# A change to a kernel

A Trainium2 kernel in raw Bass. Each change is traced through the code before it is run; then its result is given, and at the end why.

## The inputs

From the reference program:

~~~python
D_MODEL = 1024
BATCH = 1
SEQ = 512
DEPTH = 1
ATTN_WIDTH = D_MODEL // 2
ATTN_HEAD_DIM = 64
ATTN_QK_DIM = ATTN_HEAD_DIM // 2
ATTN_HEADS = ATTN_WIDTH // ATTN_HEAD_DIM
POOL_WIDTH = D_MODEL // 4
POOL_WINDOWS = (2, 4, 8, 16)
POOL_GROUPS = len(POOL_WINDOWS)
POOL_GROUP_DIM = POOL_WIDTH // POOL_GROUPS
CONV_WIDTH = D_MODEL // 4
CONV_GROUPS = 4
CONV_K = 3
MIX_WIDTH = ATTN_WIDTH + POOL_WIDTH + CONV_WIDTH
IN_WIDTH = 3 * ATTN_WIDTH + POOL_WIDTH + 3 * CONV_WIDTH
D_FF = ((8 * D_MODEL // 3 + 255) // 256) * 256
Q_BLOCK = 128
EPS = 1e-6
HEAD_DIM = 64
NA_HEADS = 8
NB_HEADS = 8
NB_KV_HEADS = 2
GRID_W = 64
NA_KH_MAX = 8
NA_KW = 16
WIN = 128
BLOCK = 128
ROPE_THETA = 10000.0
D_FF_2 = 2816
WIDTH_A = NA_HEADS * HEAD_DIM
WIDTH_BQ = NB_HEADS * HEAD_DIM
WIDTH_BKV = NB_KV_HEADS * HEAD_DIM
D_IN = 3 * WIDTH_A + WIDTH_BQ + 2 * WIDTH_BKV + 2 * D_MODEL
_drawn_inputs = setup_inputs
def setup_inputs(seed=0):
    out = dict(first_inputs(seed))
    for name, value in second_inputs(seed + 1).items():
        if name != "x":
            out[name + "_2"] = value
    return out
def setup_inputs(seed=0):
    import zlib
    import numpy as np
    out = dict(_drawn_inputs(seed))
    spreads = {}
    factors = {'lambda_q1': 8.0,
     'lambda_k1': 8.0,
     'lambda_q2': 5.505,
     'lambda_k2': 8.0,
     'ffn1_norm_2': 6.576,
     'mix_norm_2': 8.0,
     'na_rpb_2': 8.0,
     'sink_logit_2': 8.0,
     'ffn2_norm_2': 19.583,
     'final_norm_2': 7.539}
    for name, (base, spread) in spreads.items():
        noise = np.random.default_rng([zlib.crc32(name.encode()), seed]).standard_normal(out[name].shape)
        drawn = base * np.exp(spread * noise) if base else spread * noise
        out[name] = __import__('jax').numpy.asarray(drawn.astype(out[name].dtype))
    for name, factor in factors.items():
        out[name] = (out[name] * factor).astype(out[name].dtype)
    return out
~~~

## The kernel

This version passes the check below. Parts that the changes do not touch are left out, as marked.

~~~python
from contextlib import ExitStack, contextmanager
import concourse.bass as bass
import numpy as np
from concourse import mybir
P = 128
T = 512
D = 1024
KD = D // P
TT = T // P
FF = 2816
KF = FF // P
HALF = KF // 2
H = 8
DQ1 = 32
DH = 64
GRID = 64
NEAR_ROWS, NEAR_COLS = 8, 16
DR = 2 * NEAR_ROWS - 1
DC = 2 * NEAR_COLS - 1
WIN = 128
EPS = 1e-6
# ... lines 22 to 37 left out
SH1, SC1, GT1, SH2, SC2, GT2 = (KD * j for j in range(6))
N_MOD = 6 * KD
# ... lines 40 to 72 left out
def repeat(eng, times, slopes):
    before = [(c, c.n, s) for c, s in slopes]
    with eng.Fori(0, times) as i:
        for c, _, s in before:
            c.i, c.slope = i, s
        yield i
    for c, n, s in before:
        assert c.n - n == s, (c.n - n, s)
        c.n, c.i = n + s * times, None
def program(nc, ins, out):
    ctx = ExitStack()
    with ctx:
        def sem(name):
            return ctx.enter_context(nc.semaphore(name))
        BASE = 16512
        END = nc.sbuf_usable_end
        area = {"at": BASE}
        def place(name, shape, dt=F32, at=None):
            size = int(np.prod(shape[1:])) * BYTES
            size += -size % 32
            where = area["at"] if at is None else at
            if at is None:
                area["at"] += size
                assert area["at"] <= END, (name, area["at"], END)
            return nc.alloc_sbuf_tensor_at(name, list(shape), dt, offset=where)
        def region(start, limit, items):
            at, got = start, []
            for name, shape, dt in items:
                size = int(np.prod(shape[1:])) * BYTES
                got.append(place(name, shape, dt, at))
                at += size + (-size % 32)
# ... lines 104 to 111 stand in the diff
        w_lo = place("w_lo", [P, 2, HALF * P], F32R)
        ident = place("ident", [P, P])
        turn_m = place("turn_m", [P, P])
        rows = place("rows", [P, P])
        vcol = place("vcol", [P, P])
        modc = place("modc", [P, N_MOD])
        scale1 = place("scale1", [P, KD])
        scale2 = place("scale2", [P, KD])
        gff = place("gff", [P, KD])
        cact = place("cact", [P, KD])
        small = place("small", [P, 32])
# ... lines 123 to 128 left out
        acc = place("acc", [P, 2, T])
        sq = place("sq", [P, 2, 2, T])
        rs = place("rs", [P, T])
        rs_half = place("rs_half", [P, T])
        rs_fin = place("rs_fin", [P, T])
        OVER = area["at"]
        BIG_SIZE = 2 * KF * T * BYTES
        BIG = END - BIG_SIZE
        BIG -= BIG % 32
# ... lines 138 to 153 stand in the diff
            ("v1_lo", [P, TT, T], F32R), ("wt_hi", [P, 2, TT, 2 * P], F32R),
            ("wt_lo", [P, 2, TT, 2 * P], F32R), ("o1", [P, 4, T], F32), ("p1", [P, 3, 2, T], F32),
            ("alibi", [P, 2, 2 * T - P], F32), ("dist", [P, 2 * T - P], F32)])
        y_side = place("y_side", [P, 4, T], F32, at1)
        assert at1 + 4 * T * BYTES <= BIG_END
        (pool_u, pool_s, pool_d, conv_c, conv_u, wpool_bd), _ = region(OVER, BIG, [
            ("pool_u", [P, T + 16], F32), ("pool_s", [P, 2, T + 16], F32), ("pool_d", [P, T], F32),
            ("conv_c", [P, 2, T], F32), ("conv_u", [P, 2, T + 2], F32), ("wpool_bd", [P, 2, P], F32)])
# ... lines 162 to 168 left out
        (qa, ka, va_hi, va_lo, qb, vb_hi, vb_lo, near, wt2_hi, wt2_lo, za, p2), _ = region(BIG2, END, [
            ("qa", [P, 4, T], F32), ("ka", [P, 4, T], F32), ("va_hi", [P, TT, T], F32R),
            ("va_lo", [P, TT, T], F32R), ("qb", [P, 4, T], F32), ("vb_hi", [P, TT, P], F32R),
            ("vb_lo", [P, TT, P], F32R), ("near", [P, 2, DR - 1, GRID], F32),
            ("wt2_hi", [P, 2, TT, 2 * P], F32R), ("wt2_lo", [P, 2, TT, 2 * P], F32R),
            ("za", [P, KD, T], F32), ("p2", [P, 3, T], F32)])
# ... lines 175 to 181 left out
        (t_sa, t_sb, t_m), _ = region(WT_AT + 2 * size4 + KD * T * BYTES, END, [
            (n, [P, T], F32) for n in ("t_sa", "t_sb", "t_m")])
        o_tok = place("o_tok", [P, TT, D], at=BIG)
        psum = ctx.enter_context(nc.psum_tensor("psum", [P, 8, T], F32))
        n_rpb = ins["rpb"].shape[0]
        rpb_rows = nc.dram_tensor("rpb_rows", (GRID, n_rpb), F32, kind="Internal").ap()
        S_V, S_Q0, S_MIX1 = 0, 4, 6
        S_OUT1 = 20
        S_GU = [28, 88, 198]
        S_DN = [72, 132, 242]
# ... lines 192 to 198 stand in the diff
            return HALF if any(a <= s < a + 2 * KD for a in S_DN) else KD
        def pieces_of(s):
# ... lines 201 to 207 stand in the diff
        rows_landed, x_landed, const_landed = sem("rows_landed"), sem("x_landed"), sem("const_landed")
        lam_landed, dist_landed, table_landed = sem("lam_landed"), sem("dist_landed"), sem("table_landed")
        rpb_copied = sem("rpb_copied")
# ... lines 211 to 217 stand in the diff
        lam_exp, lam_prod = sem("lam_exp"), sem("lam_prod")
        cact_set, x_rms, xn_set, mod_set, x_root = sem("cact_set"), sem("x_rms"), sem("xn_set"), sem("mod_set"), sem("x_root")
        h_high, h_ready = sem("h_high"), sem("h_ready")
        v_high = sem("v_high")
        alibi_set, expd, combined, wt_high = sem("alibi_set"), sem("expd"), sem("combined"), sem("wt_high")
        pads_set, pooled, conv_ready, conved, wpool_set = sem("pads_set"), sem("pooled"), sem("conv_ready"), sem("conved"), sem("wpool_set")
        side_set, o_squared, sub_scaled, y_set = sem("side_set"), sem("o_squared"), sem("sub_scaled"), sem("y_set")
        squared, summed, acc_clear = sem("squared"), sem("summed"), sem("acc_clear")
        cols_set, scale_set, root2 = sem("cols_set"), sem("scale_set"), sem("root2")
        scaled_x = sem("scaled_x")
        gate_scaled, gate_act, hid_set, hid_high, hid_ready = (sem(n) for n in (
            "gate_scaled", "gate_act", "hid_set", "hid_high", "hid_ready"))
        x_new = sem("x_new")
        roped, y2_high = sem("roped"), sem("y2_high")
# ... lines 232 to 240 left out
        bank, before, full, free_at = {}, {}, {}, {}
        last_turn, n_full, n_free = {}, [0] * 8, [0] * 8
        def plan(name, b, complete=None, read=None):
            if complete is None:
                n_full[b] += 1
                complete = (filled[b], n_full[b])
            if read is None:
                n_free[b] += 1
                read = (emptied[b], n_free[b])
            bank[name], before[name], full[name], free_at[name] = b, last_turn.get(b), complete, read
            last_turn[b] = name
        def plan_slab(name, b, s, read=None):
            plan(name, b, (w_used, s + 1), read)
        plan("vectors", 7)
        for k in range(KD):
# ... lines 256 to 264 stand in the diff
        plan_slab(("slab", S_Q0 + 1), 6, S_Q0 + 1)
        for u in range(UN1):
            for m in range(2):
# ... lines 268 to 279 stand in the diff
            plan(("sum", name), 6)
            if two:
                plan(("scale", name), 7)
                plan(("scale2", name), 6, read=(scale_set, nth))
            else:
                plan(("scale", name), 7, read=(scale_set, nth))
        def plan_ffn(f):
            for n in range(KF):
# ... lines 288 to 293 stand in the diff
        for n in range(KD):
            plan_slab(("out1", n), 4 + n % 2, S_OUT1 + n, (x_new, NEW_X["out1"] + n + 1))
        plan_scale("ffn0", 1)
# ... lines 297 to 327 left out
        def along(value, n, i=None, step=1):
# ... lines 329 to 332 left out
        N_CONSTS = 7
# ... lines 334 to 344 left out
        def wait_filled(eng, name, n=None, i=None, step=1):
            key = name if n is None else (*name, n)
            s_, v = full[key]
            if i is not None:
                v = along(lambda m: full[(*name, m)][1], n, i, step)
            eng.wait_ge(s_, v)
            return bank[key]
        def wait_emptied(eng, name):
            eng.wait_ge(*free_at[name])
        block = ctx.enter_context(nc.Block())
        @block.tensor
        def _(pe):
            def bank_of(name):
                return bank[name]
            def take(name, n=None, i=None, step=1):
                key = name if n is None else (*name, n)
                if i is not None:
                    key = (*name, n)
                    assert before[key] == (*name, n - step)
                    pe.wait_ge(free_at[key][0], along(lambda m: free_at[(*name, m)][1], n - step, i, step))
                elif before[key] is not None:
                    pe.wait_ge(*free_at[before[key]])
                return bank[key]
# ... lines 368 to 386 left out
            pe.transpose(psum[:, 7, 0:N_ROWS], rows[0:N_ROWS, :], ident[0:N_ROWS, 0:N_ROWS]).then_inc(filled[7], 1)
            pe.wait_ge(x_landed, 16 * TT)
            for src, name in ((x_tok, "x"), (xn_tok, "xn")):
                for k in range(KD):
                    if name == "xn" and k == 0:
                        pe.wait_ge(xn_set, TT)
                    b = take((name, k))
                    for i in range(TT):
# ... lines 395 to 421 stand in the diff
                    b = take(("v1", i)) if s == S_V else i
                    for j in range(2):
                        k = 2 * (s - S_V) + j
# ... lines 425 to 429 left out
                last.then_inc(w_used, 1)
            def whole(name, s, xs=hs, ready=None):
# ... lines 432 to 434 left out
                last.then_inc(w_used, 1)
# ... lines 436 to 446 left out
            for t in range(UN1 + 4):
# ... lines 448 to 461 left out
                if 0 <= u < UN1:
# ... lines 463 to 466 left out
                    last.then_inc(filled[b], 1)
                if t >= 5 and t % 2:
# ... lines 469 to 475 left out
                    b = take(("o1", g))
                    for kt in range(TT):
# ... lines 478 to 483 stand in the diff
                    for c2, src in enumerate((pool_d, pool_t)):
                        b = take(("pool", c2))
                        pe.matmul(psum[:, b, :], wpool_bd[:, c2, :], src[:, :], start=True, stop=True)\
                          .then_inc(filled[b], 1)
            b = take("sub_sum")
            pe.wait_ge(consts_set, N_CONSTS)
            for c in range(4):
                pe.wait_ge(o_squared, c + 1)
                for i in range(TT):
# ... lines 493 to 498 stand in the diff
                for i in range(TT):
                    for j in range(2):
                        at = 8 * i + 2 * c + j
                        last = pe.matmul(psum[DH * j:DH * j + DH, b, P * i:P * i + P],
                                         rsub[:, at:at + 1].to_broadcast([P, DH]), ident[:, :], start=True, stop=True)
                last.then_inc(filled[b], 1)
            ys = YS
            def out_proj(key, s0, xs, js, ready):
                def two(n0, i=None):
                    for n in (n0, n0 + 1):
                        await_slab(s0 + n, i, 2)
                        b = take((key,), n, i, 2)
                        chunk(psum[:, b, :], s0 + n, js, xs, ready).then_inc(w_used, 1)
# ... lines 512 to 532 left out
            def ffn(f, between):
                s0 = S_GU[f]
                h0 = 8 * GEN[f"ffn{f}"]
                def pair(n, i=None):
                    for key, sl in (("gate", 0), ("up", 1)):
                        await_slab(s0 + 2 * n + sl, i, 2)
                        b = take((key, f), n, i)
                        chunk(psum[:, b, :], s0 + sl, range(KD), hs, (h_ready, h0)).then_inc(w_used, 1)
                        if n == 0 and sl == 0:
                            between()
                def down_pair(n0, i=None):
                    for n in (n0, n0 + 1):
                        for half in range(2):
                            s = S_DN[f] + 2 * n + half
                            await_slab(s, i, 4)
                            b = take(("down", f), n, i, 2) if half == 0 else bank_of(("down", f, n))
                            ks = range(HALF * half, HALF * half + HALF)
                            chunk(psum[:, b, :], s, range(HALF), [(hid_hi[:, k, :], hid_lo[:, k, :]) for k in ks],
                                  (hid_ready, KF * f + HALF * half), half == 0, half == 1).then_inc(w_used, 1)
                pair(0)
# ... lines 553 to 558 stand in the diff
            ffn(0, lambda: None)
            def scale_ffn1():
                token_sums("ffn1", "down0", 2)
                spread(("scale", "ffn1"), 8, 2)
                spread(("scale2", "ffn1"), 4, 3)
# ... lines 564 to 670 left out
            for i in range(TT):
                for half in range(2):
# ... lines 673 to 677 left out
                    last.then_inc(filled[b], 1)
        @block.sync
        def _(sp):
# ... lines 681 to 699 stand in the diff
            def load(s, src, j0=0, j1=KD, n=P):
                sp.dma_start(raw(s, j0, j1, n), src).then_inc(raw_landed[s % 2], 16)
            w1 = ins["w_in"][0].rearrange("(k p) n -> p k n", p=P)
# ... lines 703 to 711 left out
            def columns(s0, w):
                src = w.rearrange("(k p) n -> p k n", p=P)
# ... lines 714 to 717 left out
            def ffn(f, w_gate, w_up, w_down):
                gate, up = (w.rearrange("(k p) n -> p k n", p=P) for w in (w_gate, w_up))
                with repeat(sp, KF, []) as i:
                    for n, src in enumerate((gate, up)):
                        free(S_GU[f] + n, i, 2)
                        load(S_GU[f] + n, src[:, :, bass.ds(i * P, P)])
                down = w_down.rearrange("(k p) n -> p k n", p=P)
                with repeat(sp, KD, []) as i:
                    for n in range(2):
                        free(S_DN[f] + n, i, 2)
                        load(S_DN[f] + n, down[:, HALF * n:HALF * n + HALF, bass.ds(i * P, P)], 0, HALF)
# ... lines 729 to 763 left out
            for i in range(TT):
                for side in tok_set:
                    sp.wait_ge(side, i + 1)
                sp.dma_start(out[0, P * i:P * i + P, :], o_tok[:, i, :]).then_inc(out_landed, 16)
            sp.wait_ge(out_landed, 16 * TT)
        @block.scalar
        def _(act):
            act.dma_start(ident[:, :], ins["k_ident"]).then_inc(const_landed, 16)
            act.dma_start(turn_m[:, :], ins["k_turn"]).then_inc(const_landed, 16)
            for name, n in VECTORS:
                r = ROW_OF[name]
                act.dma_start(rows[r:r + n, :], ins[name]).then_inc(rows_landed, 16)
            for n, name in enumerate(("lambda_q1", "lambda_q2", "lambda_k1", "lambda_k2")):
# ... lines 777 to 783 stand in the diff
                act.wait_ge(raw_landed[s % 2], along(lambda m: landed_at[m], s, i, step))
                if s >= 2:
                    act.wait_ge(w_used, s - 1 if i is None else i * step + s - 1)
                n = tiles_of(s) * P
                act.activation(w_hi[:, s % 2, 0:n], w_raw[:, s % 2, 0:n], ACT.Identity).then_inc(w_high, 1)
            wait_emptied(act, "vectors")
            c0 = ROW_OF["c"]
            act.activation(cact[:, :], vcol[:, c0:c0 + KD], ACT.Silu).then_inc(cact_set, 1)
            act.wait_ge(x_landed, 16 * TT)
            for i in range(TT):
                if i:
                    act.wait_ge(x_rms, i)
                act.activation(junk[:, :], x_tok[:, i, :], ACT.Square, accum_out=rcol[:, i:i + 1]).then_inc(x_rms, 1)
            act.wait_ge(x_rms, TT)
            act.wait_ge(consts_set, N_CONSTS)
            act.activation(rcol[:, 4:8], rcol[:, 0:4], ACT.Sqrt, bias=eps, scale=1.0 / D).then_inc(x_root, 1)
            act.wait_ge(lam_prod, 1)
            act.activation(lamrow[:, 194:196], lamrow[:, 192:194], ACT.Exp).then_inc(lam_exp, 1)
# ... lines 802 to 813 stand in the diff
                               scale=scale1[:, k:k + 1]).then_inc(h_high, 1)
                if k == 0:
                    split_high(0)
            def alibi_table(h):
# ... lines 818 to 820 left out
                else:
                    act.wait_ge(dist_landed, 16)
# ... lines 823 to 917 left out
            def out_chunks(phase, s0, col=None):
                with repeat(act, KD // 2, []) as i:
                    for n in range(2):
# ... lines 921 to 923 left out
                        if col is not None:
                            next_h(n, i, 2, col_of(col, n, i, 2))
                        square(n, i)
            out_chunks("out1", S_OUT1)
            def root(name):
# ... lines 929 to 934 stand in the diff
                               scale=scale2[:, k:k + 1]).then_inc(h_high, 1)
            def ffn(f, between, down, last=False):
                s0 = S_GU[f]
                def pair(n, i=None):
                    split_high(s0 + 2 * n + 1, i, 2)
                    if n == 0:
                        between()
                    if f == 0:
                        b = wait_filled(act, ("gate", f), n, i)
                        act.activation(t_silu[:, :], psum[:, b, :], ACT.Silu).then_inc(gate_act, 1)
                    else:
                        v = KF * (f - 1) + n + 1
                        act.wait_ge(gate_scaled, v if i is None else i + v)
                        act.activation(t_silu[:, :], t_gate[:, :], ACT.Silu).then_inc(gate_act, 1)
                    split_high(s0 + 2 * n + 2, i, 2)
                    v = KF * f + n + 1
                    act.wait_ge(hid_set, v if i is None else i + v)
                    act.activation(hid_hi[:, slot_of(n, i), :], t_hid[:, :], ACT.Identity).then_inc(hid_high, 1)
                pair(0)
                with repeat(act, KF - 2, []) as i:
                    pair(1, i)
                pair(KF - 1)
                def down_pair(n0, i=None):
                    for n in (n0, n0 + 1):
                        s = S_DN[f] + 2 * n
                        wait_summed(f"down{f}", n, i, 2 if f == 0 else 1)
                        split_high(s + 1, i, 4)
                        if not (last and n == KD - 1):
                            split_high(s + 2, i, 4)
                        down(n, i)
                with repeat(act, KD // 2 - 1, []) as i:
                    down_pair(0, i)
                down_pair(KD - 2)
            def down0(n, i):
# ... lines 969 to 999 left out
            for t in range(UN2 + 5):
# ... lines 1001 to 1019 left out
                if t < UN2:
                    windowed, _, _, _, head, kts = unit2(t)
# ... lines 1022 to 1050 left out
        def _(dve):
            steps = Count()
            def done(ins_):
# ... lines 1054 to 1060 stand in the diff
            dve.tensor_copy(vcol[:, 0:N_ROWS], psum[:, b, 0:N_ROWS]).then_inc(emptied[b], 1)
            dve.wait_ge(lam_landed, 80)
            done(dve.tensor_tensor(lamrow[:, 128:192], lamrow[:, 0:64], lamrow[:, 64:128], ALU.mult))
            dve.tensor_reduce(lamrow[:, 192:194], lamrow[:, 128:192].rearrange("p (a d) -> p a d", a=2),
                              mybir.AxisListType.X, ALU.add).then_inc(lam_prod, 1)
            dve.tensor_scalar(neg_sink, sink, -1.0, None, ALU.mult).then_inc(lam_set, 1)
            dve.wait_ge(lam_exp, 1)
            dve.scalar_tensor_tensor(out=neg_lam, in0=lamrow[:, 195:196], scalar=-LAMBDA_INIT, in1=lamrow[:, 194:195],
                                     op0=ALU.add, op1=ALU.subtract).then_inc(lam_set, 1)
            dve.wait_ge(emptied[7], 1)
            s0 = ROW_OF["g_subln"]
            dve.tensor_scalar(sub8[:, :], vcol[:, s0:s0 + 4], 1.0 - LAMBDA_INIT, None, ALU.mult).then_inc(lam_set, 1)
            g0, f0 = ROW_OF["g_final"], ROW_OF["ffn1_norm_2"]
            dve.tensor_tensor(gff[:, :], vcol[:, g0:g0 + KD], vcol[:, f0:f0 + KD], ALU.mult).then_inc(lam_set, 1)
            dve.wait_ge(x_root, 1)
            done(dve.reciprocal(rcol[:, 8:12], rcol[:, 4:8]))
            for i in range(TT):
                dve.tensor_scalar(xn_tok[:, i, :], x_tok[:, i, :], rcol[:, 8 + i:9 + i], None, ALU.mult).then_inc(xn_set, 1)
# ... lines 1079 to 1090 stand in the diff
                dve.tensor_tensor(w_lo[:, s % 2, 0:n], w_raw[:, s % 2, 0:n], w_hi[:, s % 2, 0:n].bitcast(F32),
                                  ALU.subtract).then_inc(w_ready, 1)
# ... lines 1093 to 1099 stand in the diff
                                       ALU.mult, ALU.add))
                low(h_lo[:, k, :], hm[:, m, :], h_hi[:, k, :], k)
                if k == 0:
# ... lines 1103 to 1105 left out
            for i in range(TT):
                b = bank[("v1", i)]
                dve.wait_ge(v_high, i + 1)
                dve.tensor_tensor(v1_lo[:, i, :], psum[:, b, :], v1_hi[:, i, :].bitcast(F32), ALU.subtract)\
                   .then_inc(emptied[b], 1)
# ... lines 1111 to 1116 stand in the diff
                    j = t // 2 - 1
                    kind, c = KINDS1[j]
                    if kind == "xc":
# ... lines 1120 to 1122 left out
                        dve.tensor_tensor(conv_u[:, c, 1:T + 1], psum[:, b, :], conv_c[:, c, :], ALU.mult)\
                           .then_inc(emptied[b], 1)
                    elif kind == "bg":
                        dve.wait_ge(conved, c + 1)
                        b = wait_filled(dve, ("slab", S_MIX1 + j))
                        dve.tensor_tensor(y_side[:, 2 + c, :], psum[:, b, :], conv_c[:, c, :], ALU.mult)\
                           .then_inc(emptied[b], 1)
# ... lines 1130 to 1148 left out
                if 0 <= u < UN1:
# ... lines 1150 to 1155 left out
                    dve.scalar_tensor_tensor(out=p1[:, n, 0, :], in0=p1[:, n, 0, :], scalar=st[:, 4:5],
                                             in1=p1[:, n, 1, :], op0=ALU.mult, op1=ALU.add).then_inc(combined, 1)
                if t == UN1:
                    for n, c in enumerate((2, 3)):
                        low(h_lo[:, 4 + c, :], y_side[:, c, :], h_hi[:, 4 + c, :], 8 + n)
            for c in range(2):
# ... lines 1162 to 1167 stand in the diff
                dve.scalar_tensor_tensor(out=k1[:, c, :], in0=o1[:, c, :], scalar=sub8[:, c:c + 1], in1=psum[:, b, :],
                                         op0=ALU.mult, op1=ALU.mult).then_inc(y_set, 1)
                dve.wait_ge(y_set, c + 1)
# ... lines 1171 to 1173 left out
            def wait_new(phase, n, i, step):
                v = NEW_X[phase] + n + 1
                dve.wait_ge(x_new, v if i is None else i * step + v)
            def add_gated(name, phase, n, i, gt):
                b = wait_filled(dve, name, n, i, 2)
                at = slot_of(n, i, 2)
                dve.scalar_tensor_tensor(out=x[:, at, :], in0=psum[:, b:b + 1, :], scalar=modc[:, slot_of(gt + n, i, 2)],
                                         in1=x[:, at, :], op0=ALU.mult, op1=ALU.add).then_inc(x_new, 1)
                wait_new(phase, n, i, 2)
            def next_low(phase, gen, n, i, col):
# ... lines 1184 to 1186 left out
                dve.scalar_tensor_tensor(out=h_lo[:, at, :], in0=x[:, at, :], scalar=col, in1=h_hi[:, at, :].bitcast(F32),
                                         op0=ALU.mult, op1=ALU.subtract).then_inc(h_ready, 1)
# ... lines 1189 to 1192 left out
            def token_scale(name):
                wait_emptied(dve, ("sum", name))
                dve.reciprocal(rcol[:, 4:8], rcol[:, 0:4]).then_inc(cols_set, 1)
            def take_scale(name):
                b = wait_filled(dve, ("scale", name))
                dve.tensor_copy(rs[:, :], psum[:, b, :]).then_inc(scale_set, 1)
                dve.wait_ge(*free_at[("scale", name)])
# ... lines 1200 to 1205 stand in the diff
                dve.tensor_tensor(hm[:, k % 2, :], x[:, k, :], rs[:, :], ALU.mult).then_inc(scaled_x, 1)
                dve.wait_ge(scaled_x, k + 1)
                dve.wait_ge(h_high, 8 * GEN["ffn0"] + k + 1)
                done(dve.tensor_scalar(hm[:, k % 2, :], hm[:, k % 2, :], scale2[:, k:k + 1],
                                       modc[:, SH2 + k:SH2 + k + 1], ALU.mult, ALU.add))
                low(h_lo[:, k, :], hm[:, k % 2, :], h_hi[:, k, :], 8 * GEN["ffn0"] + k)
            def ffn(f, between, before_down, down, last=False):
                s0 = S_GU[f]
                def pair(n, i=None):
                    split_low(s0 + 2 * n + 1, i, 2)
                    if n == 0:
                        between()
                    if f:
                        b = wait_filled(dve, ("gate", f), n, i)
                        dve.tensor_tensor(t_gate[:, :], psum[:, b, :], rs[:, :], ALU.mult).then_inc(gate_scaled, 1)
                    split_low(s0 + 2 * n + 2, i, 2)
                    v = KF * f + n + 1
                    dve.wait_ge(gate_act, v if i is None else i + v)
                    b = wait_filled(dve, ("up", f), n, i)
                    dve.tensor_tensor(t_hid[:, :], psum[:, b, :], t_silu[:, :], ALU.mult).then_inc(hid_set, 1)
                    dve.wait_ge(hid_set, v if i is None else i + v)
                    dve.wait_ge(hid_high, v if i is None else i + v)
                    at = slot_of(n, i)
                    dve.tensor_tensor(hid_lo[:, at, :], t_hid[:, :], hid_hi[:, at, :].bitcast(F32), ALU.subtract)\
                       .then_inc(hid_ready, 1)
                pair(0)
                with repeat(dve, KF - 2, []) as i:
                    pair(1, i)
                pair(KF - 1)
                before_down()
                def down_pair(n0, i=None):
                    for n in (n0, n0 + 1):
                        s = S_DN[f] + 2 * n
                        split_low(s + 1, i, 4)
                        if not (last and n == KD - 1):
                            split_low(s + 2, i, 4)
                        down(n, i)
                with repeat(dve, KD // 2 - 1, []) as i:
                    down_pair(0, i)
                down_pair(KD - 2)
# ... lines 1246 to 1252 stand in the diff
                dve.wait_ge(cols_set, 2)
                done(dve.tensor_tensor(rcol[:, 12:16], ms2[:, :], rcol[:, 8:12], ALU.mult))
                dve.tensor_tensor(rcol[:, 12:16], rcol[:, 12:16], rcol[:, 8:12], ALU.mult).then_inc(root2, 1)
                dve.wait_ge(root2, 2)
                done(dve.reciprocal(rcol[:, 4:8], rcol[:, 0:4]))
                dve.tensor_tensor(rcol[:, 4:8], rcol[:, 4:8], rcol[:, 8:12], ALU.mult).then_inc(cols_set, 1)
                b = wait_filled(dve, ("scale", "ffn1"))
                dve.tensor_copy(rs_fin[:, :], psum[:, b, :]).then_inc(emptied[b], 1)
                b = wait_filled(dve, ("scale2", "ffn1"))
                dve.tensor_copy(rs[:, :], psum[:, b, :]).then_inc(scale_set, 1)
                dve.wait_ge(*free_at[("scale2", "ffn1")])
                done(dve.tensor_scalar(rs_half[:, :], rs[:, :], 0.5, None, ALU.mult))
            def final_norm():
                for k in range(KD):
                    last = dve.scalar_tensor_tensor(out=x[:, k, :], in0=x[:, k, :], scalar=vcol[:, g0 + k:g0 + k + 1],
# ... lines 1268 to 1295 left out
            for i in range(TT):
                last = dve.scalar_tensor_tensor(out=vb_lo[:, i, :], in0=psum[:, b, P * i:P * i + P],
# ... lines 1298 to 1322 left out
            for t in range(UN2 + 5):
                if t < UN2 and t % 4 == 0:
                    split_low(S_MIX2 + t // 4 + 1)
                if 4 <= t <= UN2 and t % 4 == 0:
# ... lines 1327 to 1331 left out
                    else:
                        dst = ka[:, j // 2, :] if j < 8 else za[:, j - 8, :]
# ... lines 1334 to 1415 left out
        def _(pool):
            steps = Count()
            def done(ins_):
# ... lines 1419 to 1424 stand in the diff
            for g in range(4):
                r = DH * (g % 2)
                pool.dma_start(wpool_bd[r:r + DH, g // 2, r:r + DH], ins["w_pool"][0, g]).then_inc(wpool_landed, 16)
            done(pool.memset(pool_u[:, :], 0.0))
# ... lines 1429 to 1431 left out
            pool.memset(small[:, 24:25], 0.0).then_inc(wpool_set, 1)
# ... lines 1433 to 1436 left out
            for c, dst in enumerate((pool_d, pool_t)):
# ... lines 1438 to 1444 left out
                for half in range(2):
                    r = slice(DH * half, DH * half + DH)
# ... lines 1447 to 1452 stand in the diff
                taps = [vcol[:, w0 + 2 * j + c:w0 + 2 * j + c + 1] for j in range(3)]
                done(pool.tensor_scalar(conv_c[:, c, :], conv_u[:, c, 0:T], taps[0], None, ALU.mult))
                for j in (1, 2):
                    done(pool.tensor_scalar(pool_s[:, 0, 0:T], conv_u[:, c, j:T + j], taps[j], None, ALU.mult))
                    last = pool.tensor_tensor(conv_c[:, c, :], conv_c[:, c, :], pool_s[:, 0, 0:T], ALU.add)
# ... lines 1458 to 1461 left out
            def sums(phase, clear, kinds=1):
                if clear:
                    wait_filled(pool, ("sum", clear))
                    done(pool.memset(acc[:, 0:kinds, :], 0.0))
                else:
                    pool.memset(acc[:, 0:kinds, :], 0.0).then_inc(summed, SUM0)
                    pool.wait_ge(summed, SUM0)
                with repeat(pool, KD // 2, []) as i:
                    for n in range(2):
                        for m in range(kinds):
                            v = SQUARES[phase] + kinds * n + m + 1
# ... lines 1473 to 1479 stand in the diff
                pool.dma_start(dst[:, :], ins[name]).then_inc(table_landed, 16)
            sums("down1", "ffn1")
            pool.wait_ge(x_new, NEW_X["down1"] + KD)
            pool.dma_start(cos_sb[:, :], ins["k_cos"]).then_inc(table_landed, 16)
            def near_load(h):
                for odd in range(2):
                    at = PAD + h * DR * DC + (1 - odd) * DC + NEAR_COLS - 1
                    src = bass.AP(tensor=rpb_rows.tensor, offset=at, ap=[[n_rpb - 1, GRID], [DC, DR - 1], [1, GRID]])
                    pool.dma_start(near[GRID * odd:GRID * odd + GRID, h % 2, :, :], src).then_inc(near_landed[h % 2], 16)
# ... lines 1489 to 1501 left out
def kernel(**inputs):
# ... lines 1503 to 1516 left out
    ins = {k[3:]: nc.dram_tensor(k, v.shape, mybir.dt.from_np(v.dtype), kind="ExternalInput").ap()
# ... lines 1518 to 1522 left out
~~~

## The check

Each version is built for the chip and then run in the instruction-level simulator with its race detector on. The run must end, and the outputs must be finite and agree with the reference within bounds. A version can fail by a data race, a semaphore race, a deadlock, NaN or inf, wrong values, a read of memory that it has not written, or a refusal by the build. The simulator fills memory that was never written with NaN and refuses most reads of bytes that still belong to an earlier tile.

## Change 1, to the kernel above

~~~diff
--- before.py
+++ after.py
@@ -104,8 +104,10 @@
                 assert at <= limit, (name, at, limit)
             return got, at
         x = place("x_res", [P, KD, T])
+        x_tok = place("x_tok", [P, TT, D], at=area["at"])
         o_scaled = place("o_scaled", [P, KD, T], at=area["at"])
         h_hi = place("h_hi", [P, KD, T], F32R)
+        xn_tok = place("xn_tok", [P, TT, D], at=area["at"])
         h_lo = place("h_lo", [P, KD, T], F32R)
         w_raw = place("w_raw", [P, 2, HALF * P])
         w_hi = place("w_hi", [P, 2, HALF * P], F32R)
@@ -138,16 +140,16 @@
         BIG_END = BIG + BIG_SIZE
         eps = small[:, 0:1]
         mean_d = small[:, 1:2]
-        one = small[0:1, 2:3]
+        one_col = small[:, 2:3]
         neg_lam = small[:, 3:4]
         sink = small[:, 4:12]
         neg_sink = small[:, 14:22]
         mean_h = small[:, 12:14]
         (hid_hi, hid_lo), _ = region(BIG, BIG_END, [("hid_hi", [P, KF, T], F32R), ("hid_lo", [P, KF, T], F32R)])
         (t_gate, t_silu, t_hid), _ = region(OVER, BIG, [(n, [P, T], F32) for n in ("t_gate", "t_silu", "t_hid")])
-        (x_tok, xn_tok, xn_t, mod_row), at0 = region(BIG, BIG_END, [
-            ("x_tok", [P, TT, D], F32), ("xn_tok", [P, TT, D], F32), ("xn_t", [P, KD, T], F32),
-            ("mod_row", [1, N_MOD * P], F32)])
+        (xn_t, ada_w), _ = region(BIG, BIG_END, [("xn_t", [P, KD, T], F32), ("ada_w", [P, 4, KD * T], F32)])
+        ada_row = sq[:, :, :, :].rearrange("p a b t -> p a (b t)")
+        mod_acc = acc[:, :, :].rearrange("p a t -> p (a t)")
         (junk, hm), _ = region(OVER, BIG, [("junk", [P, D], F32), ("hm", [P, 2, T], F32)])
         (q1, k1, v1_hi, v1_lo, wt_hi, wt_lo, o1, p1, alibi, dist), at1 = region(BIG, BIG_END, [
             ("q1", [P, 4, T], F32), ("k1", [P, 4, T], F32), ("v1_hi", [P, TT, T], F32R),
@@ -192,7 +194,7 @@
         S_PROJ2, S_QB, S_MIX2 = 148, 154, 158
         S_MERGE, S_OUT2 = 174, 190
         N_SLABS = 258
-        N_ADA = N_MOD
+        MOD_STEP = {10: GT1 // KD, 22: SH2 // KD}
         UN1, UN2 = 32, 64
         N_MIX1 = S_OUT1 - S_MIX1
         def tiles_of(s):
@@ -201,7 +203,7 @@
             if S_QB <= s < S_QB + 4:
                 return 2
             return 3 if S_MERGE <= s < S_OUT2 and s % 2 else 1
-        landed_at, total = [], [N_ADA // 2 * 16] * 2
+        landed_at, total = [], [0, 0]
         for s_ in range(N_SLABS):
             total[s_ % 2] += 16 * pieces_of(s_)
             landed_at.append(total[s_ % 2])
@@ -211,7 +213,10 @@
         wpool_landed, count_landed, out_landed = sem("wpool_landed"), sem("count_landed"), sem("out_landed")
         raw_landed = [sem("raw_landed0"), sem("raw_landed1")]
         near_landed = [sem("near_landed0"), sem("near_landed1")]
-        ada_used, w_high, w_ready, w_used = sem("ada_used"), sem("w_high"), sem("w_ready"), sem("w_used")
+        ada_landed = [sem(f"ada_landed{j}") for j in range(4)]
+        row_landed = [sem("row_landed0"), sem("row_landed1")]
+        mod_summed = sem("mod_summed")
+        w_high, w_ready, w_used = sem("w_high"), sem("w_ready"), sem("w_used")
         filled = [sem(f"bank_filled{b}") for b in range(8)]
         emptied = [sem(f"bank_emptied{b}") for b in range(8)]
         consts_set, lam_set = sem("consts_set"), sem("lam_set")
@@ -256,9 +261,7 @@
             plan(("x", k), k % 4)
         for k in range(KD):
             plan(("xn", k), 4 + k % 3)
-        for r in range(N_ADA // 4):
-            plan(("ada", r), r % 2, (ada_used, 4 * r + 4))
-        plan("mod", 7)
+        plan(("mod", 0), 7)
         for i in range(TT):
             plan_slab(("v1", i), i, S_V + 3)
         plan_slab(("slab", S_Q0), 7, S_Q0)
@@ -268,12 +271,15 @@
                 plan(("s1", u, m), 2 * (u % 2) + m)
             plan(("t1", u), 4 + u % 2)
         for g in range(UN1 // 2):
+            if 2 * g + 4 in MOD_STEP:
+                plan(("mod", MOD_STEP[2 * g + 4]), 6)
             plan(("o1", g), 6)
         for s_ in range(S_MIX1, S_OUT1):
             plan_slab(("slab", s_), 7, s_)
         plan(("pool", 0), 0)
         plan(("pool", 1), 1)
         plan("sub_sum", 7)
+        plan(("mod", SC2 // KD), 7)
         for c in range(4):
             plan(("sub", c), c, read=(y_set, c + 1))
         def plan_scale(name, nth, two=False):
@@ -288,6 +294,8 @@
                 m, s = KF * f + n + 1, S_GU[f] + 2 * n
                 plan_slab(("gate", f, n), 4 if n == 0 else 0, s, (gate_scaled, m - KF) if f else (gate_act, m))
                 plan_slab(("up", f, n), 5 if n == 0 else 1, s + 1, (hid_set, m))
+            if f == 0:
+                plan(("mod", GT2 // KD), 7)
             for n in range(KD):
                 plan_slab(("down", f, n), 2 + n % 2, S_DN[f] + 2 * n + 1,
                           (t_set, KD * (f - 1) + n + 1) if f else (x_new, NEW_X["down0"] + n + 1))
@@ -395,27 +403,22 @@
                         last = pe.transpose(psum[:, b, P * i:P * i + P], src[:, i, P * k:P * k + P], ident[:, :])
                     last.then_inc(filled[b], 1)
             pe.wait_ge(cact_set, 1)
-            def ada_rows(i=None):
-                for r in range(2):
-                    b = take(("ada",), r, None) if i is None else take(("ada",), r + 2, i, 2)
-                    for q in range(4):
-                        sl = (4 * r + q) % 2
-                        landed = 16 * ((4 * r + q) // 2 + 1)
-                        pe.wait_ge(raw_landed[sl], landed if i is None else i * 64 + 64 + landed)
-                        for k in range(KD):
-                            last = pe.matmul(psum[0:1, b, P * q:P * q + P], cact[:, k:k + 1],
-                                             w_raw[:, sl, P * k:P * k + P], start=k == 0, stop=k == KD - 1)
-                        last.then_inc(ada_used, 1)
-            ada_rows()
-            with repeat(pe, N_ADA // 8 - 1, []) as i:
-                ada_rows(i)
-            wait_emptied(pe, ("ada", N_ADA // 4 - 2))
-            wait_emptied(pe, ("ada", N_ADA // 4 - 1))
-            b = take("mod")
-            pe.wait_ge(consts_set, N_CONSTS)
-            for n in range(N_MOD):
-                last = pe.matmul(psum[:, b, n:n + 1], mod_row[0:1, P * n:P * n + P], one, start=True, stop=True)
+            b = take(("mod", 0))
+            for n in range(2 * KD):
+                if n % 4 == 0:
+                    pe.wait_ge(ada_landed[n // 4], 16)
+                for k in range(KD):
+                    at = T * k + P * (n % 4)
+                    last = pe.matmul(psum[:, b, n:n + 1], ada_w[:, n // 4, at:at + P], cact[:, k:k + 1],
+                                     start=k == 0, stop=k == KD - 1)
             last.then_inc(filled[b], 1)
+            def mod_columns(j):
+                pe.wait_ge(consts_set, N_CONSTS)
+                pe.wait_ge(mod_summed, j - 1)
+                b = take(("mod", j))
+                for n in range(KD):
+                    last = pe.matmul(psum[:, b, n:n + 1], mod_acc[:, P * n:P * n + P], one_col, start=True, stop=True)
+                last.then_inc(filled[b], 1)
             for s in range(S_V, S_V + 4):
                 await_slab(s)
                 for i in range(TT):
@@ -478,6 +481,8 @@
                         last = three(psum[:, b, 0:2 * P], v1_hi[:, kt, P * c:P * c + P], v1_lo[:, kt, P * c:P * c + P],
                                      wt_hi[:, g % 2, kt, :], wt_lo[:, g % 2, kt, :], kt == 0, kt == TT - 1)
                     last.then_inc(filled[b], 1)
+                if t in MOD_STEP:
+                    mod_columns(MOD_STEP[t])
                 if t == UN1:
                     pe.wait_ge(wpool_set, 1)
                     pe.wait_ge(pooled, 2)
@@ -493,6 +498,7 @@
                     last = pe.matmul(psum[:, b, 8 * i + 2 * c:8 * i + 2 * c + 2], q1[:, c, P * i:P * i + P], mean_h,
                                      start=True, stop=True)
             last.then_inc(filled[b], 1)
+            mod_columns(SC2 // KD)
             pe.wait_ge(sub_scaled, 1)
             for c in range(4):
                 b = take(("sub", c))
@@ -553,6 +559,8 @@
                 pair(1)
                 with repeat(pe, KF - 2, []) as i:
                     pair(2, i)
+                if f == 0:
+                    mod_columns(GT2 // KD)
                 down_pair(0)
                 with repeat(pe, KD // 2 - 1, []) as i:
                     down_pair(2, i)
@@ -681,19 +689,11 @@
             for i in range(TT):
                 sp.dma_start(x_tok[:, i, :], ins["x"][0, P * i:P * i + P, :]).then_inc(x_landed, 16)
             ada = ins["w_ada"][0].rearrange("(k p) n -> p k n", p=P)
-            for s in range(2):
-                sp.dma_start(w_raw[:, s, 0:KD * P].rearrange("p (k n) -> p k n", k=KD),
-                             ada[:, :, P * s:P * s + P]).then_inc(raw_landed[s], 16)
-            with repeat(sp, N_ADA // 2 - 1, []) as i:
-                for s in range(2):
-                    src = ada[:, :, bass.ds(i * 2 * P + P * (s + 2), P)]
-                    sp.wait_ge(ada_used, i * 2 + s + 1)
-                    sp.dma_start(w_raw[:, s, 0:KD * P].rearrange("p (k n) -> p k n", k=KD), src)\
-                      .then_inc(raw_landed[s], 16)
+            for j in range(4):
+                sp.dma_start(ada_w[:, j, :].rearrange("p (k n) -> p k n", k=KD), ada[:, :, T * j:T * j + T])\
+                  .then_inc(ada_landed[j], 16)
             def free(s, i=None, step=1):
-                if s < 2:
-                    sp.wait_ge(ada_used, N_ADA - 1 + s)
-                else:
+                if s >= 2:
                     sp.wait_ge(w_ready, s - 1 if i is None else i * step + s - 1)
             def raw(s, j0=0, j1=KD, n=P):
                 return w_raw[:, s % 2, j0 * P:j1 * P].rearrange("p (k n) -> p k n", n=n)
@@ -777,7 +777,6 @@
                 act.dma_start(lamrow[:, DQ1 * n:DQ1 * n + DQ1], ins[name].to_broadcast([P, DQ1]))\
                    .then_inc(lam_landed, 16)
             act.dma_start(sink, ins["sink_logit_2"].to_broadcast([P, H])).then_inc(lam_landed, 16)
-            act.dma_start(dist[:, :], ins["k_dist"]).then_inc(dist_landed, 16)
             for c in range(2):
                 act.dma_start(count_sb[c], ins["k_count"][:, c, :]).then_inc(count_landed, 16)
             def split_high(s, i=None, step=1):
@@ -802,12 +801,8 @@
             for k in range(KD):
                 b = wait_filled(act, ("x", k))
                 act.activation(x[:, k, :], psum[:, b, :], ACT.Identity).then_inc(emptied[b], 1)
-            with repeat(act, N_ADA // 8, []) as i:
-                for r in range(2):
-                    b = wait_filled(act, ("ada",), r, i, 2)
-                    act.activation(mod_row[0:1, bass.ds(i * 8 * P + 4 * P * r, 4 * P)], psum[0:1, b, :], ACT.Identity)\
-                       .then_inc(emptied[b], 1)
-            act.wait_ge(mod_set, 2)
+            act.wait_ge(mod_set, 1)
+            act.dma_start(dist[:, :], ins["k_dist"]).then_inc(dist_landed, 16)
             for k in range(KD):
                 wait_emptied(act, ("xn", k))
                 act.activation(h_hi[:, k, :], xn_t[:, k, :], ACT.Identity, bias=modc[:, SH1 + k:SH1 + k + 1],
@@ -929,6 +924,7 @@
                 b = wait_filled(act, ("sum", name))
                 act.activation(rcol[:, 0:4], psum[:, b, 0:4], ACT.Sqrt, bias=eps).then_inc(emptied[b], 1)
             root("ffn0")
+            act.wait_ge(mod_set, 2)
             for k in range(KD):
                 act.wait_ge(scaled_x, k + 1)
                 act.activation(h_hi[:, k, :], hm[:, k % 2, :], ACT.Identity, bias=modc[:, SH2 + k:SH2 + k + 1],
@@ -1054,7 +1050,7 @@
                 ins_.then_inc(dve_step, 1)
                 steps.n += 1
                 dve.wait_ge(dve_step, steps.now())
-            for at, value in ((eps, EPS), (mean_d, 1.0 / D), (one, 1.0), (small[0:DH, 12:13], 1.0 / DH),
+            for at, value in ((eps, EPS), (mean_d, 1.0 / D), (one_col, 1.0), (small[0:DH, 12:13], 1.0 / DH),
                               (small[DH:P, 12:13], 0.0), (small[0:DH, 13:14], 0.0), (small[DH:P, 13:14], 1.0 / DH)):
                 dve.memset(at, value).then_inc(consts_set, 1)
             b = wait_filled(dve, "vectors")
@@ -1079,12 +1075,16 @@
             for k in range(KD):
                 b = wait_filled(dve, ("xn", k))
                 dve.tensor_copy(xn_t[:, k, :], psum[:, b, :]).then_inc(emptied[b], 1)
-            b = wait_filled(dve, "mod")
-            dve.tensor_tensor(modc[:, :], psum[:, b, 0:N_MOD], vcol[:, 0:N_MOD], ALU.add).then_inc(emptied[b], 1)
-            wait_emptied(dve, "mod")
-            for dst, at, g in ((scale1, SC1, "g_mix"), (scale2, SC2, "g_ffn")):
+            def mod_group(j, n):
+                b = wait_filled(dve, ("mod", j))
+                dve.tensor_tensor(modc[:, KD * j:KD * j + n], psum[:, b, 0:n], vcol[:, KD * j:KD * j + n], ALU.add)\
+                   .then_inc(emptied[b], 1)
+                wait_emptied(dve, ("mod", j))
+            def mod_scale(dst, at, g):
                 dve.scalar_tensor_tensor(out=dst[:, :], in0=modc[:, at:at + KD], scalar=1.0,
                                          in1=vcol[:, ROW_OF[g]:ROW_OF[g] + KD], op0=ALU.add, op1=ALU.mult).then_inc(mod_set, 1)
+            mod_group(0, 2 * KD)
+            mod_scale(scale1, SC1, "g_mix")
             def split_low(s, i=None, step=1):
                 dve.wait_ge(w_high, s + 1 if i is None else i * step + s + 1)
                 n = tiles_of(s) * P
@@ -1093,7 +1093,7 @@
             def low(dst, whole_, high, n, i=None, step=1):
                 dve.wait_ge(h_high, n + 1 if i is None else i * step + n + 1)
                 dve.tensor_tensor(dst, whole_, high.bitcast(F32), ALU.subtract).then_inc(h_ready, 1)
-            dve.wait_ge(mod_set, 2)
+            dve.wait_ge(mod_set, 1)
             for k in range(KD):
                 m = k % 2
                 done(dve.tensor_scalar(hm[:, m, :], xn_t[:, k, :], scale1[:, k:k + 1], modc[:, SH1 + k:SH1 + k + 1],
@@ -1111,6 +1111,8 @@
             split_low(5)
             split_low(6)
             for t in range(UN1 + 5):
+                if t - 1 in MOD_STEP:
+                    mod_group(MOD_STEP[t - 1], KD)
                 if t < 2 * N_MIX1 and t % 2 == 0:
                     split_low(S_MIX1 + t // 2 + 1)
                 if 2 <= t <= 2 * N_MIX1 and t % 2 == 0:
@@ -1162,6 +1164,8 @@
                 low(h_lo[:, 4 + c, :], y_side[:, c, :], h_hi[:, 4 + c, :], 10 + c)
             wait_emptied(dve, "sub_sum")
             dve.reciprocal(rsub[:, :], rsub[:, :]).then_inc(sub_scaled, 1)
+            mod_group(SC2 // KD, KD)
+            mod_scale(scale2, SC2, "g_ffn")
             wait_emptied(dve, ("o1", UN1 // 2 - 1))
             for c in range(4):
                 b = wait_filled(dve, ("sub", c))
@@ -1200,6 +1204,7 @@
                 done(dve.tensor_scalar(rs_half[:, :], rs[:, :], 0.5, None, ALU.mult))
             token_scale("ffn0")
             take_scale("ffn0")
+            dve.wait_ge(mod_set, 2)
             for k in range(KD):
                 if k >= 2:
                     dve.wait_ge(h_ready, 8 * GEN["ffn0"] + k - 1)
@@ -1246,7 +1251,7 @@
             def down0(n, i):
                 add_gated(("down", 0), "down0", n, i, GT2)
                 next_low("down0", GEN["ffn1"], n, i, gff[:, slot_of(n, i, 2)])
-            ffn(0, lambda: None, lambda: None, down0)
+            ffn(0, lambda: None, lambda: mod_group(GT2 // KD, KD), down0)
             def scale_ffn1():
                 wait_emptied(dve, ("sum", "ffn1"))
                 dve.reciprocal(rcol[:, 8:12], rcol[:, 0:4]).then_inc(cols_set, 1)
@@ -1419,6 +1424,29 @@
                 ins_.then_inc(pool_step, 1)
                 steps.n += 1
                 pool.wait_ge(pool_step, steps.now())
+            rows_loaded = [0, 0]
+            def mod_row(j, k):
+                pool.dma_start(ada_row[:, k % 2, :], ins["w_ada"][0, P * k:P * k + P, D * j:D * j + D])\
+                    .then_inc(row_landed[k % 2], 16)
+            def mod_products(j):
+                for k in range(KD):
+                    if k + 1 < KD:
+                        mod_row(j, k + 1)
+                    rows_loaded[k % 2] += 16
+                    pool.wait_ge(row_landed[k % 2], rows_loaded[k % 2])
+                    if k == 0:
+                        done(pool.tensor_scalar(mod_acc, ada_row[:, 0, :], cact[:, 0:1], None, ALU.mult))
+                    else:
+                        done(pool.tensor_tensor(ada_row[:, k % 2, :], ada_row[:, k % 2, :],
+                                                cact[:, k:k + 1].to_broadcast([P, D]), ALU.mult))
+                        last = pool.tensor_tensor(mod_acc, mod_acc, ada_row[:, k % 2, :], ALU.add)
+                        if k + 1 < KD:
+                            done(last)
+                last.then_inc(mod_summed, 1)
+                pool.wait_ge(mod_summed, j - 1)
+            mod_row(GT1 // KD, 0)
+            pool.wait_ge(cact_set, 1)
+            mod_products(GT1 // KD)
             pool.dma_start(rpb_rows, ins["rpb"].unsqueeze(0).to_broadcast([GRID, n_rpb])).then_inc(rpb_copied, 16)
             pool.wait_ge(h_ready, KD)
             done(pool.memset(wpool_bd[:, :, :], 0.0))
@@ -1447,6 +1475,9 @@
                     done(pool.tensor_tensor(dst[r, :], pool_s[r, half, 8:8 + T], count_sb[c][r, :], ALU.mult))
                 pool.tensor_tensor(dst[:, :], dst[:, :], pool_u[:, 8:8 + T], ALU.subtract).then_inc(pooled, 1)
                 pool.wait_ge(pooled, c + 1)
+            mod_row(SH2 // KD, 0)
+            wait_filled(pool, ("mod", GT1 // KD))
+            mod_products(SH2 // KD)
             w0 = ROW_OF["conv_w"]
             for c in range(2):
                 wait_emptied(pool, ("slab", S_MIX1 + KINDS1.index(("xc", c))))
@@ -1473,7 +1504,15 @@
                             pool.wait_ge(squared, i * 2 * kinds + v)
                             pool.tensor_tensor(acc[:, m, :], acc[:, m, :], sq[:, n, m, :], ALU.add).then_inc(summed, 1)
                             pool.wait_ge(summed, i * 2 * kinds + v + SUM0)
+            mod_row(SC2 // KD, 0)
+            wait_filled(pool, ("mod", SH2 // KD))
+            mod_products(SC2 // KD)
+            wait_filled(pool, ("mod", SC2 // KD))
             sums("out1", None)
+            mod_row(GT2 // KD, 0)
+            wait_filled(pool, ("sum", "ffn0"))
+            mod_products(GT2 // KD)
+            wait_filled(pool, ("mod", GT2 // KD))
             sums("down0", "ffn0", 2)
             pool.wait_ge(hid_ready, 2 * KF)
             for dst, name in ((sin_sb, "k_sin"), (band, "k_band"), (near_mask, "k_near")):
~~~

### Trace

1. Hunks in order.
- `x_tok` moves onto `h_hi`, `xn_tok` onto `h_lo`. `one` becomes `one_col` [P,1].
- `mod_row` leaves; `ada_w` [P,4,4096] joins `xn_t` in BIG. `ada_row` views `sq`, `mod_acc` views `acc`.
- `MOD_STEP` is {10: 2, 22: 3}; the `landed_at` totals start at 0.
- `ada_used` goes; `ada_landed[4]`, `row_landed[2]` and `mod_summed` arrive.
- Bank plans: mod 0 in 7, mods 2 and 3 in 6, mod 4 in 7 after `sub_sum`, mod 5 in 7 after ffn0's gate/up.
- PE: 16 direct columns, then `mod_columns(j)` at t=10, t=22, after `sub_sum`, and before ffn0's down.
- SP: four ada loads, and `free` does not wait for s<2. ACT: `dist` is loaded later, with `mod_set` 1 and then 2. DVE: `mod_group`, `mod_scale`. Pool: `mod_row`, `mod_products`.

2. Space in BIG. BIG_SIZE is 2·22·512·4 = 90112 bytes. `xn_t` takes 16384 and `ada_w` 4·4096·4 = 65536, ending at 81920, which leaves 8192 free. The two moved tiles consume no area: `at=area["at"]` leaves the cursor alone. `x_tok` is 4·1024·4 = 16384 bytes, exactly `h_hi`; `xn_tok` matches `h_lo`.

3. Can `h_hi` be written while `x_tok` is still read? The readers are PE transposes, ACT Square and DVE's `xn_tok` scaling. ACT writes `h_hi` after `act.wait_ge(mod_set, 1)`. DVE raises that after mod 0 is filled, and PE issues mod 0 after every transpose. PE's xn transposes waited `xn_set` TT, covering DVE's reads; Square was covered by `x_rms` TT. `h_lo` is written by DVE after it waited for every xn bank, so `xn_tok` reads are over too.

4. What lies over `ada_w`, bytes 16384..81920 of BIG? `v1_hi` starts at 16384, `dist` covers 76800..80384, and `y_side` starts at 80384. Could the `dist` DMA hit live weights? It is issued only after `mod_set` 1, hence after PE's last ada matmul and after all four `ada_landed` waits; the move of that line closes it. `v1_hi` needs v1 results, which PE issues later. `q1` and `k1` now lie over `xn_t`; their data need slabs using all of h, and those `h_ready` increments follow DVE's reads of `xn_t`, while ACT's `h_high` follows its own.

5. Values of mod 0. n=0 reads `ada_w[:,0,512k:512k+128]` with `cact[:,k]`; n=7 reads j=1, offset 384; n=15 reads j=3, offset 384. That is column 128n of w_ada, 0..2047: SH1 and SC1. Each 8-step group closes before the next start. The start clears bits and not data, as the Trainium skill's PSUM page states, so finished columns survive. `modc[:,0:16]` receives them.

6. Values of the others. GT1=16, SH2=24, SC2=32, GT2=40 give j=2..5. `mod_acc[p,n]` sums `cact[p,k]`·w_ada[128k+p, 1024j+n]. The matmul with `one_col` contracts 128 partitions into column n of the bank. `one_col` is now written on all partitions; PE waits `consts_set` 7, still seven memsets. The Pool operands are all SBUF and F32, with no PSUM access.

7. Row buffers. k=0: row 1 is issued, row 0 awaited at 16, and the product is done. k=1: row 2 goes into slot 0, whose reader finished. k=2: row 3 goes into slot 1; the k=1 add was closed by `done(last)`. k=7: no further load, and the last add carries `mod_summed`, awaited at j-1 = 1,2,3,4. Next j's row 0 reuses slot 0, last read at k=6. Could two DMAs meet one semaphore count? Each slot has one in flight, and each set adds 64 per semaphore. That satisfies the one-semaphore-per-slot advice on the Trainium skill's DMA page.

8. `mod_acc` reuse. j=3 starts after `wait_filled(pool, ("mod", 2))`; j=4 after mod 3; `sums("out1")` clears after mod 4. j=5 starts after ("sum","ffn0") is filled, so PE's read of `acc` is over. `sums("down0")` clears after mod 5.

9. `sq` shared with ACT's squares. Out1 squares need out1 slabs, which PE issues after `mod_columns(4)`, and that waits `mod_summed` 3. Row DMA (5,0) follows the last `summed` wait in `sums("out1")`, so those squares are written and read. Down0 squares need PE down results, after `mod_columns(5)` waited `mod_summed` 4. Both directions are ordered.

10. Bank 6 order. PE runs o1 g at t=5+2g: g=2 at 9, g=3 at 11. The plan puts mod 2 before g=3 because 2·3+4=10. For 22, g=9 runs at t=23 and g=8 at t=21. DVE serves the mods at t=11 and t=23. Might o1 g=2 be evacuated too late? Its evacuation line is left out; ACT's loop ends one step past PE's, which suits t+1, so t=10 for g=2.

11. Bank 7 order. vectors, mod 0, slab S_Q0, mix slabs, `sub_sum`, mod 4, scale ffn0, mod 5, scale ffn1. PE issues in that order. mod 5 waits `scale_set` 1; scale ffn1 waits mod 5's emptying, done by DVE in `before_down`. DVE raises `sub_scaled` before it blocks on mod 4, and PE issues mod 4 without needing it.

12. Pool against PE for deadlock. GT1 needs only `cact_set`, so t=10 is served. SH2 needs `pooled` work and mod 2, and PE needs it at t=22. Could the pool slabs come later than that? Each DVE slab step is 2(j+1), so they must be among the first ten or so of 14; the order in KINDS1 is left out. Of PE's work, the convolution waits only for mod 2 beyond its old inputs. SC2 needs mod 3, which PE reaches before needing `mod_summed` 3.

13. Publication of `modc`. `mod_group` waits its own `emptied` before `mod_scale` or `add_gated` reads. `scale2` is formed after groups 3 and 4; ACT and DVE both wait `mod_set` 2 before ffn0's h. GT2 is awaited before the down stage. `b_ada` columns come from `vcol`, already awaited by `emptied[7]` 1.

14. Removed waits. `free` for s<2 needs none, because `w_raw` has no ada data now and these are its first writes. `landed_at` correctly restarts at 0. The homes of `count_sb` and `pool_t` are left out; if either shares `acc` or `sq`, the early products would clobber it, but no printed line shows that.

15. Weighing. No printed line yields a fault. The riskiest new access is `mod_products` over `acc` and `sq`, closed by the `wait_filled(pool, ("mod", …))` lines and by PE's `mod_summed` waits. Residual risk lies in the omitted KINDS1 order and the `count_sb` placement. The forecast is a pass.

Verdict before the run: it passes the check (chance of passing: 77 in 100).

### Result

The version passed the check.

## Why change 1 passed

A near version failed with a data race:

~~~text
RaceCondition: Single-core race (core 0)
WRITE(dist_97) without proper synchronization with prior op WRITE(ada_w_85) that updates ada_landed3 to 16, but this WRITE only waited on ada_landed3 >= 0. Both are SDMA packets (numbered per (queue, engine) ring, over the whole run, in the order their producers registered them): prior is packets on HWDGE queue of SP (qSPDynamicHW) engines 0,1,2,3,4,5,6,7,8,9,10,11,12,13,14,15 (#7 on engine 0); current is packets on HWDGE queue of Activation (qActDynamicHW) engines 0,1,2,3,4,5,6,7,8,9,10,11,12,13,14,15 (#19 on engine 0): different DMA queues, and nothing but a waited semaphore orders packets a [cut]
[cut]
~~~

From that version to this one:

~~~diff
--- before.py
+++ after.py
@@ -778,5 +778,4 @@
                    .then_inc(lam_landed, 16)
             act.dma_start(sink, ins["sink_logit_2"].to_broadcast([P, H])).then_inc(lam_landed, 16)
-            act.dma_start(dist[:, :], ins["k_dist"]).then_inc(dist_landed, 16)
             for c in range(2):
                 act.dma_start(count_sb[c], ins["k_count"][:, c, :]).then_inc(count_landed, 16)
@@ -804,4 +803,5 @@
                 act.activation(x[:, k, :], psum[:, b, :], ACT.Identity).then_inc(emptied[b], 1)
             act.wait_ge(mod_set, 1)
+            act.dma_start(dist[:, :], ins["k_dist"]).then_inc(dist_landed, 16)
             for k in range(KD):
                 wait_emptied(act, ("xn", k))
~~~

`ada_w` starts 16384 bytes into `BIG`, and each of its four slices is 16384 bytes, so slice 3 fills 65536 to 81920. `dist` lies at 76800 to 80384, inside that slice.

In the kernel before the change the early setup tiles in this region ended with `mod_row` at 73728, below `dist`. The early load from the ACT queue was therefore harmless.

Now `act.wait_ge(mod_set, 1)` stands before `act.dma_start(dist[:, :], ins["k_dist"])`. DVE raises `mod_set` in `mod_scale(scale1, SC1, "g_mix")`, after `mod_group(0, 2 * KD)` has waited for the filled bank. PE fills it only after `pe.wait_ge(ada_landed[n // 4], 16)` for all four slices and after its last read of `ada_w`. The chain orders `dist` behind both the write and the reads.

The near version issued `dist` before any such wait. Its message names exactly this pair: `WRITE(dist_97)` against `WRITE(ada_w_85)`, which takes `ada_landed3` to 16 while the later write "only waited on ada_landed3 >= 0". The deciding rule, that only a waited semaphore orders packets of different DMA queues, is in the message. The Trainium skill's DMA page likewise names the completion semaphore as the ordering a kernel author has.

The trace in hindsight. The forecast was right. Step 4 decided it: it placed `dist` at 76800..80384 over `ada_w` and closed it with the moved load behind `mod_set` 1. The near run bears that out. Step 15 ranks `mod_products` as the riskiest access instead; that is a choice of emphasis, and the overlap was already closed.

Steps 10 and 12 rested on left-out lines (the place of each `o1` evacuation, the order in `KINDS1`), and step 14 on the homes of `count_sb` and `pool_t`. The pass settles those doubts for the simulator: no deadlock, race or clobbering arose there. It settles nothing about the chip.

To carry over. When a staging buffer grows or moves over a shared region, add up the byte ranges of every tile there. For any early DMA into an overlapped tile, check that its queue first waits on a chain covering both the old tile's loads and its last reads.
